# A change to a kernel

A Trainium2 kernel in Tile. Each change is traced through the code before it is run; then its result is given, and at the end why.

## The inputs

From the reference program:

~~~python
D_MODEL = 2048
BATCH = 1
SEQ = 256
DEPTH = 1
D_MIX = D_MODEL
D_LRU = D_MIX // 2
D_RET = D_MIX - D_LRU
LRU_BLOCKS = 8
LRU_BLOCK_W = D_LRU // LRU_BLOCKS
CONV_W = 4
LRU_C = 8.0
RET_HEADS = 8
RET_HD = D_RET // RET_HEADS
CHUNK = 128
ROPE_BASE = 10000.0
D_FF = ((8 * D_MODEL + 3 * 256 - 1) // (3 * 256)) * 256
EPS = 1e-6
SPLITS = (D_LRU, 2 * D_LRU, 2 * D_LRU + D_RET, 2 * D_LRU + 2 * D_RET, 2 * D_LRU + 3 * D_RET)
D_IN = 2 * D_LRU + 4 * D_RET
kernel_name = "hymba_rglru_retention_hybrid"
_drawn_inputs = setup_inputs
def setup_inputs(seed: int = 0) -> dict:
    key = jax.random.key(seed)
    ks = jax.random.split(key, 20)
    f32 = jnp.float32
    def nrm(k, shape, scale):
        return jax.random.normal(k, shape, f32) * scale
    u = jax.random.uniform(ks[8], (DEPTH, D_LRU), f32, 0.9, 0.999)
    s = u ** (1.0 / LRU_C)
    lru_lambda = jnp.log(s) - jnp.log1p(-s)
    return {
        "x": nrm(ks[0], (BATCH, SEQ, D_MODEL), 1.0),
        "ln1_w": 1.0 + nrm(ks[1], (DEPTH, D_MODEL), 0.02),
        "w_in": nrm(ks[2], (DEPTH, D_MODEL, D_IN), D_MODEL ** -0.5),
        "conv_w": nrm(ks[3], (DEPTH, CONV_W, D_LRU), CONV_W ** -0.5),
        "conv_b": nrm(ks[4], (DEPTH, D_LRU), 0.01),
        "gate_a_w": nrm(ks[5], (DEPTH, LRU_BLOCKS, LRU_BLOCK_W, LRU_BLOCK_W), LRU_BLOCK_W ** -0.5),
        "gate_a_b": nrm(ks[6], (DEPTH, D_LRU), 0.01),
        "gate_x_w": nrm(ks[7], (DEPTH, LRU_BLOCKS, LRU_BLOCK_W, LRU_BLOCK_W), LRU_BLOCK_W ** -0.5),
        "gate_x_b": nrm(ks[9], (DEPTH, D_LRU), 0.01),
        "lru_lambda": lru_lambda,
        "ret_gn_w": 1.0 + nrm(ks[10], (DEPTH, D_RET), 0.02),
        "w_out": nrm(ks[11], (DEPTH, D_MIX, D_MODEL), D_MIX ** -0.5),
        "ln2_w": 1.0 + nrm(ks[12], (DEPTH, D_MODEL), 0.02),
        "w_ffn_gate": nrm(ks[13], (DEPTH, D_MODEL, D_FF), D_MODEL ** -0.5),
        "w_ffn_up": nrm(ks[14], (DEPTH, D_MODEL, D_FF), D_MODEL ** -0.5),
        "w_ffn_down": nrm(ks[15], (DEPTH, D_FF, D_MODEL), D_FF ** -0.5),
        "final_norm_w": 1.0 + nrm(ks[16], (D_MODEL,), 0.02),
    }
def setup_inputs(seed=0):
    import zlib
    import numpy as np
    out = dict(_drawn_inputs(seed))
    spreads = {}
    factors = {'ln1_w': 2.929,
     'conv_b': 9.048,
     'gate_a_b': 64.0,
     'gate_x_b': 64.0,
     'ret_gn_w': 6.952,
     'ln2_w': 4.275,
     'final_norm_w': 8.456}
    for name, (base, spread) in spreads.items():
        noise = np.random.default_rng([zlib.crc32(name.encode()), seed]).standard_normal(out[name].shape)
        drawn = base * np.exp(spread * noise) if base else spread * noise
        out[name] = __import__('jax').numpy.asarray(drawn.astype(out[name].dtype))
    for name, factor in factors.items():
        out[name] = (out[name] * factor).astype(out[name].dtype)
    return out
~~~

## The kernel

This version passes the check below. Parts that the changes do not touch are left out, as marked.

~~~python
import math
from contextlib import ExitStack
import concourse.bass as bass
import concourse.tile as tile
from concourse import mybir
from concourse._compat import with_exitstack
F32 = mybir.dt.float32
F32R = mybir.dt.float32r
AF = mybir.ActivationFunctionType
ALU = mybir.AluOpType
PSUM = bass.MemoryType.PSUM
P = 128
D = 2048
S = 256
KT = D // P
DFF = 5632
FT = DFF // P
NLRU = 8
NH = 8
EPS = 1e-6
TINY = 1e-30
C_LN1, C_LN2, C_CW, C_CB, C_BA, C_BX, C_LAM, C_GN = 0, 16, 32, 64, 72, 80, 88, 96
N_SMALL = 104
SUMMED = ((), (4, 5), (2, 3), (1, 2, 3)) + ((0, 1, 2, 3),) * 9
SUMMED_OUT, SUMMED_FFN = (4, 5), (0, 1, 2, 3)
PLAIN = ((4, 5, 6, 7, 0, 1, 2, 3),) * 2 + (tuple(range(8)),) * 11
STEPS = ("pppspppspp", "ppspdpsdpp", "pdpsdpspspp", "pspsdpsdpsdp") + ("psdhsdhsdhsdhp",) * 8 + ("psdpsdpsddp",)
EARLY_DOWN = (0, 1, 2)
SUMMED_DOWN = (9, 12, 15, 17, 19), (5, 7, 9, 11, 13, 15, 17)
ORDER_DOWN = (3, 4, 0, 5, 6, 1, 7, 8, 2) + tuple(range(9, 22)), tuple(range(22))
@with_exitstack
def tile_hymba_layer(ctx: ExitStack, tc: tile.TileContext, A: dict, out: bass.AP):
    nc = tc.nc
    v, act, pool, pe = nc.vector, nc.scalar, nc.gpsimd, nc.tensor
    cpool = ctx.enter_context(tc.tile_pool(name="consts", bufs=1))
    apool = ctx.enter_context(tc.tile_pool(name="acts", bufs=60))
    rpool = ctx.enter_context(tc.tile_pool(name="raw", bufs=6))
    wpool = ctx.enter_context(tc.tile_pool(name="split", bufs=4))
    early = ctx.enter_context(ExitStack())
    xpool = early.enter_context(tc.tile_pool(name="resid", bufs=8))
    epool = early.enter_context(tc.tile_pool(name="conv", bufs=2))
    tpool = early.enter_context(tc.tile_pool(name="tmp", bufs=6))
    late, resid, more, turn_of = [], [xpool], [], [0]
    extra = ExitStack()
    pmm = ctx.enter_context(tc.tile_pool(name="pmm", bufs=4, space=PSUM))
    paux = ctx.enter_context(tc.tile_pool(name="paux", bufs=4, space=PSUM))
    counter = [0]
    def nm(s):
        counter[0] += 1
        return f"{s}_{counter[0]}"
    def act_tile(name, dt=F32):
        return apool.tile([P, 512], dt, tag="act", name=nm(name))
    def res_tile(name, dt=F32):
        return resid[0].tile([P, 512], dt, tag="xh", name=nm(name))
    def split_tiles():
        turn_of[0] += 1
        pool_ = more[1] if more and turn_of[0] % 3 == 0 else wpool
        return [pool_.tile([P, 1024], F32R, tag=g, name=nm(g)) for g in ("wh", "wl")]
    def raw_tile(brief=False):
        pool_ = more[0] if more and brief else rpool
        return pool_.tile([P, 1024], F32, tag="raw", name=nm("raw"))
    def late_tile(name, dt=F32):
        return late[0].tile([P, 512], dt, tag="late", name=nm(name))
    def tmp(name):
        return tpool.tile([P, S], F32, tag="tmp", name=nm(name))
    def bank(name):
        return pmm.tile([P, 512], F32, tag="mm", name=nm(name))
    def aux(name):
        return paux.tile([P, 512], F32, tag="aux", name=nm(name))
    xt = []
    for i in range(KT // 2):
        xt.append(xpool.tile([P, 512], F32, tag="xh", name=f"x_{i}"))
    small = cpool.tile([P, N_SMALL], F32, name="small")
    def xs(k):
        return xt[k // 2][:, (k % 2) * S : (k % 2) * S + S]
    ident = cpool.tile([P, P], F32, name="ident")
    ones = cpool.tile([P, P], F32, name="ones")
    eps_t = cpool.tile([P, 1], F32, name="eps_t")
    v.memset(ones, 1.0)
    v.memset(eps_t, EPS)
    warm = cpool.tile([P, 1], F32, name="warm")
    act.activation(out=warm, in_=eps_t, func=AF.Tanh)
    ps_warm = aux("warm")
    for _ in range(9):
        pe.matmul(ps_warm[:, :P], ones, ones, start=True, stop=True)
    def col(c):
        return small[:, c : c + 1]
    def split(dst_h, dst_l, src):
        act.copy(out=dst_h, in_=src)
        v.tensor_tensor(out=dst_l, in0=src, in1=dst_h.bitcast(F32), op=ALU.subtract)
    class Unit:
        n_loads = 2
        def __init__(self, src, pieces=1, before=None, after=None):
            self.src, self.pieces, self.before, self.after = src, pieces, before, after
            self.h, self.l = [], []
        def load(self, j):
            raw = raw_tile()
            h, l = split_tiles()
            n = 1024 // self.pieces
            for p in range(self.pieces):
                o = p * n
                nc.sync.dma_start(out=raw[:, o : o + n], in_=self.src[:, j * 1024 + o : j * 1024 + o + n])
                if self.before:
                    self.before(j * self.pieces + p)
            for p in range(self.pieces):
                o = p * n
                split(h[:, o : o + n], l[:, o : o + n], raw[:, o : o + n])
                if self.after:
                    self.after(j * self.pieces + p)
            self.h.append(h)
            self.l.append(l)
        def part(self, k, w, c0, cw):
            o = k * w + c0
            j, o = o // 1024, o % 1024
            return self.h[j][:, o : o + cw], self.l[j][:, o : o + cw]
    halfway = []
    program = []
    def mm_fm1(ps, wh, wl, hl, first, last):
        pe.matmul(ps, wh, hl[:, :S], start=first, stop=False)
        pe.matmul(ps, wh, hl[:, S:], start=False, stop=False)
        pe.matmul(ps, wl, hl[:, :S], start=False, stop=last)
    def mm_tm(ps, hl, t, wh, wl, first, last):
        if isinstance(hl, tuple):
            h, l, o = hl
            ah, al = h[:, o + t * P : o + t * P + P], l[:, o + t * P : o + t * P + P]
        else:
            ah, al = hl[:, t * P : t * P + P], hl[:, S + t * P : S + t * P + P]
        pe.matmul(ps, ah, wh, start=first, stop=False)
        pe.matmul(ps, ah, wl, start=False, stop=False)
        pe.matmul(ps, al, wh, start=False, stop=last)
    def halves(ps, dst):
        act.copy(out=dst, in_=ps[:, S : 2 * S])
        v.tensor_tensor(out=dst, in0=ps[:, :S], in1=dst, op=ALU.add)
    def fm_tile(unit, acts, order, post, room=bank):
        def run():
            ps = room("fm")
            for n in range(0, len(order), 2):
                if n == 8 and halfway:
                    halfway.pop()()
                two = [(*unit.part(k, P, 0, P), acts[k]) for k in order[n : n + 2]]
                for i, (wh, _, hl) in enumerate(two):
                    pe.matmul(ps, wh, hl, start=n + i == 0, stop=False)
                for i, (_, wl, hl) in enumerate(two):
                    pe.matmul(ps[:, :S], wl, hl[:, :S], start=False, stop=n + i == len(order) - 1)
            post(ps)
        program.append(([unit], run))
    def tm_block(units, acts, post, together=1, split=()):
        pieces = [(0, 0, 512)] + [(1, c0, cw) for c0, cw in split or [(0, 512)]]
        ps = {}
        def mm(unit, i, k, piece):
            t, c0, cw = piece
            wh, wl = unit.part(k, 512, c0, cw)
            first, last = i == 0 and k == 0, i == len(units) - 1 and k == 3
            mm_tm(ps[piece][:, c0 : c0 + cw], acts(4 * i + k), t, wh, wl, first, last)
        def chunk(first, group):
            def run():
# ... lines 157 to 172 left out
        for i in range(n):
            program.append(([units[i]], chunk(i, [units[i]])))
        program.append((units[n:], chunk(n, units[n:])))
    later = []
    def defer(steps, f):
        later.append([steps, f])
    def tick():
        due = []
        for e in later:
            e[0] -= 1
        due = [e for e in later if e[0] <= 0]
        for e in due:
            later.remove(e)
        for e in due:
            e[1]()
    def rsqrt_small(dst, var, scale, n):
        t0 = cpool.tile([P, n], F32, name=nm("rs0"))
        t1 = cpool.tile([P, n], F32, name=nm("rs1"))
        act.activation(out=t1, in_=var, func=AF.Sqrt, scale=scale, bias=eps_t)
        v.tensor_scalar(out=t0, in0=var, scalar1=scale, scalar2=EPS, op0=ALU.mult, op1=ALU.add)
        v.reciprocal(out=t1, in_=t1)
        v.tensor_tensor(out=t0, in0=t0, in1=t1, op=ALU.mult)
        v.tensor_tensor(out=t0, in0=t0, in1=t1, op=ALU.mult)
        v.tensor_scalar(out=t0, in0=t0, scalar1=-0.5, scalar2=1.5, op0=ALU.mult, op1=ALU.add)
        v.tensor_tensor(out=dst, in0=t0, in1=t1, op=ALU.mult)
    def rms_scale(sumsq, r_tok, r_bc, then=None):
        ps = aux("rms")
        for t in range(2):
            pe.matmul(ps[:, 2 * t : 2 * t + 2], sumsq[:, t * P : t * P + P], ones[:, 0:2], start=True, stop=True)
        rsqrt_small(r_tok, ps[:, 0:4:2], 1.0 / D, 2)
        dg = tmp("diag")
        for t in range(2):
            v.tensor_scalar(
                out=dg[:, t * P : t * P + P], in0=ident, scalar1=r_tok[:, t : t + 1], scalar2=None, op0=ALU.mult
            )
        def spread():
            ps2 = aux("rmsb")
            pe.matmul(ps2[:, :S], ones, dg, start=True, stop=True)
            act.copy(out=r_bc, in_=ps2[:, :S])
            if then:
                then()
        halfway.append(spread)
    r1_tok = cpool.tile([P, 2], F32, name="r1_tok")
    r1 = cpool.tile([P, S], F32, name="r1")
    r2_tok = cpool.tile([P, 2], F32, name="r2_tok")
    sumsq = cpool.tile([P, 512], F32, name="sumsq")
    u = [None] * KT
    def make_u(k):
        hl = act_tile("u", F32R)
        act.activation(out=hl[:, :S], in_=xs(k), func=AF.Copy, scale=col(C_LN1 + k))
        v.scalar_tensor_tensor(
            out=hl[:, S:], in0=xs(k), scalar=col(C_LN1 + k), in1=hl[:, :S].bitcast(F32),
            op0=ALU.mult, op1=ALU.subtract,
        )
        u[k] = hl
    def squares():
        for i in range(KT // 2):
            sq = act_tile("sq") if i else sumsq
            act.activation(out=sq, in_=xt[i], func=AF.Square)
            if i:
                pool.tensor_tensor(out=sumsq, in0=sumsq, in1=sq, op=ALU.add)
        pool.tensor_tensor(out=sumsq[:, :S], in0=sumsq[:, :S], in1=sumsq[:, S:], op=ALU.add)
    gw = [None] * 4
    c2 = cpool.tile([P, NLRU], F32, name="c2")
    xcs = [None] * NLRU
    xc = [None] * 4
    tt = [None] * 4
    iu = [None] * 4
    hs = [None] * 4
    def pair(lst, n, name):
        if lst[n // 2] is None:
            lst[n // 2] = act_tile(name)
        return lst[n // 2][:, (n % 2) * S : (n % 2) * S + S]
    def load_gates():
        for i in range(4):
            raw = act_tile("gw")
            nc.sync.dma_start(out=raw, in_=A["gates"][i])
            gw[i] = (act_tile("gh", F32R), act_tile("gl", F32R))
            split(gw[i][0], gw[i][1], raw)
    def lru_decay():
        lam = small[:, C_LAM : C_LAM + NLRU]
        n8 = [P, NLRU]
        al, e, q, s, p = (cpool.tile(n8, F32, name=nm("lam")) for _ in range(5))
        v.scalar_tensor_tensor(out=al, in0=lam, scalar=-1.0, in1=lam, op0=ALU.mult, op1=ALU.max)
        act.activation(out=e, in_=al, func=AF.Tanh, scale=1.0 / 16.0)
        v.tensor_scalar(out=q, in0=e, scalar1=1.0, scalar2=None, op0=ALU.add)
        v.reciprocal(out=q, in_=q)
# ... lines 260 to 273 left out
    def lru_in(n, ps):
        xe = epool.tile([P, 260], F32, tag="xe", name=nm("xe"))
# ... lines 276 to 279 left out
        c = pair(xc, n, "xc")
        act.activation(out=c, in_=xe[:, 0:S], func=AF.Identity, scale=col(C_CW + n), bias=col(C_CB + n))
        for tap in range(1, 4):
            v.scalar_tensor_tensor(
# ... lines 284 to 287 left out
    def lru_gate(n):
        c = pair(xc, n, "xc")
        ps = aux("gate")
# ... lines 291 to 293 left out
        r, i = tmp("r"), tmp("i")
        act.activation(out=r, in_=ps[:, :S], func=AF.Sigmoid, bias=col(C_BA + n))
        act.activation(out=i, in_=ps[:, S:], func=AF.Sigmoid, bias=col(C_BX + n))
        t = pair(tt, n, "tt")
        act.activation(out=t, in_=r, func=AF.Tanh, scale=c2[:, n : n + 1])
        v.tensor_scalar(out=t, in0=t, scalar1=TINY, scalar2=None, op0=ALU.max)
        pool.tensor_tensor(out=pair(iu, n, "iu"), in0=i, in1=c, op=ALU.mult)
    root = [None] * 4
    def lru_roots():
        for i in range(4):
            root[i] = act_tile("root")
            act.activation(out=root[i], in_=tt[i], func=AF.Sqrt)
    def lru_scan(n):
        t, s = pair(tt, n, "tt"), pair(root, n, "root")
        p, a, b = tmp("p"), tmp("a"), tmp("b")
        v.scalar_tensor_tensor(out=p, in0=t, scalar=1.0, in1=s, op0=ALU.add, op1=ALU.mult)
        v.reciprocal(out=p, in_=p)
        v.scalar_tensor_tensor(out=a, in0=t, scalar=1.0, in1=s, op0=ALU.subtract, op1=ALU.mult)
        v.scalar_tensor_tensor(out=a, in0=a, scalar=-1.0, in1=p, op0=ALU.mult, op1=ALU.mult)
        act.activation(out=b, in_=s, func=AF.Square)
        v.tensor_tensor(out=b, in0=b, in1=t, op=ALU.add)
        v.tensor_tensor(out=b, in0=b, in1=p, op=ALU.mult)
        v.tensor_tensor(out=b, in0=b, in1=pair(iu, n, "iu"), op=ALU.mult)
        v.tensor_tensor_scan(out=pair(hs, n, "hs"), data0=a, data1=b, initial=0.0, op0=ALU.mult, op1=ALU.add)
    y, yf = [None] * (KT // 2), [None] * (KT // 2)
    def y_half(k):
        if k % 2 == 0:
            yf[k // 2] = act_tile("yf")
        return yf[k // 2][:, (k % 2) * S : (k % 2) * S + S]
    def y_done(k):
        if k % 2:
            y[k // 2] = Left(yf[k // 2], k // 2 in SUMMED_OUT)
    def lru_out(n, ps):
        g, q = tmp("g"), tmp("q")
        halves(ps, g)
        v.tensor_tensor(out=g, in0=g, in1=r1, op=ALU.mult)
        act.activation(out=q, in_=g, func=AF.Square, scale=math.sqrt(0.044715))
        v.scalar_tensor_tensor(out=q, in0=q, scalar=1.0, in1=g, op0=ALU.add, op1=ALU.mult)
        act.activation(out=q, in_=q, func=AF.Tanh, scale=math.sqrt(2.0 / math.pi))
        v.scalar_tensor_tensor(out=g, in0=q, scalar=1.0, in1=g, op0=ALU.add, op1=ALU.mult)
        v.scalar_tensor_tensor(
            out=y_half(n), in0=g, scalar=0.5, in1=pair(hs, n, "hs"), op0=ALU.mult, op1=ALU.mult
        )
        y_done(n)
        cb, t = divmod(n, 2)
        htok[cb, t] = res_tile("htok")
        nc.sync.dma_start(out=htok[cb, t], in_=A["x_tok"][t * P : t * P + P, cb * 512 : cb * 512 + 512])
    trig = [None]
    cr = cpool.tile([P, S], F32, name="cr")
    sr = cpool.tile([P, S], F32, name="sr")
    decay = [None] * NH
    qk = {}
    vv = [None] * 4
    sg = [None] * 4
    oo = [None] * 4
    def load_ret():
        for h in range(NH):
            decay[h] = act_tile("decay")
            pool.dma_start(out=decay[h][:, :384], in_=A["decay"][h])
    def rope_tables():
        pool.tensor_tensor(out=cr, in0=trig[0][:, :S], in1=r1, op=ALU.mult)
        pool.tensor_tensor(out=sr, in0=trig[0][:, S:], in1=r1, op=ALU.mult)
    half = {}
    def qk_half(which, j, e, ps):
        t = tmp("qk")
        halves(ps, t)
        half[(which, j, e)] = t
        if e == 1:
            a, b = half.pop((which, j, 0)), t
            o = act_tile("rope")
            m, n = tmp("m"), tmp("n")
            pool.tensor_tensor(out=m, in0=b, in1=sr, op=ALU.mult)
            pool.tensor_tensor(out=n, in0=a, in1=sr, op=ALU.mult)
            v.tensor_tensor(out=a, in0=a, in1=cr, op=ALU.mult)
            v.tensor_tensor(out=b, in0=b, in1=cr, op=ALU.mult)
            for g in range(2):
                rows, cs = slice(64 * g, 64 * g + 64), slice(S * g, S * g + S)
# ... lines 371 to 373 left out
    def v_out(c, t, ps):
        vv[2 * t + c] = act_tile("v")
        act.activation(out=vv[2 * t + c], in_=ps, func=AF.Copy, scale=r1_tok[:, t : t + 1])
    def rg_out(c, t, ps):
        g, s = act_tile("rg"), act_tile("sg")
        act.activation(out=g, in_=ps, func=AF.Copy, scale=r1_tok[:, t : t + 1])
        act.activation(out=s, in_=g, func=AF.Tanh, scale=0.5)
        v.scalar_tensor_tensor(out=s, in0=s, scalar=1.0, in1=g, op0=ALU.add, op1=ALU.mult)
        sg[2 * t + c] = s
    def head(h):
        cs = slice(S * (h % 2), S * (h % 2) + S)
        q, k = qk[("q", h // 2)][:, cs], qk[("k", h // 2)][:, cs]
        ps = aux("sc")
# ... lines 387 to 390 left out
        def pv():
# ... lines 392 to 397 left out
            for t in range(2):
# ... lines 399 to 401 left out
                st = epool.tile([P, 6], F32, tag="st", name=nm("st"))
# ... lines 403 to 405 left out
    mv = cpool.tile([P, 16, 2], F32, name="mv")
    gr = cpool.tile([P, 16], F32, name="gr")
    gnh = cpool.tile([P, NH], F32, name="gnh")
    gm = cpool.tile([P, 16], F32, name="gm")
    def group_norm(c):
# ... lines 411 to 413 left out
        for t in range(2):
            o = oo[2 * t + c]
            for h in range(4):
                n = 8 * c + 4 * t + h
                oh = o[:, h * P : h * P + P]
                act.activation(out=oh, in_=oh, func=AF.Identity, scale=gr[:, n : n + 1], bias=gm[:, n : n + 1])
            v.tensor_tensor(out=o, in0=o, in1=sg[2 * t + c], op=ALU.mult)
        if c == 0:
            v.tensor_scalar(out=gnh, in0=small[:, C_GN : C_GN + NH], scalar1=0.5, scalar2=None, op0=ALU.mult)
    def ret_y(h):
        ps = aux("yt")
        for t in range(2):
            o = oo[2 * t + h // 4][:, (h % 4) * P : (h % 4) * P + P]
            pe.transpose(ps[:, t * P : t * P + P], o, ident)
        act.activation(out=y_half(NLRU + h), in_=ps[:, :S], func=AF.Copy, scale=gnh[:, h : h + 1])
        y_done(NLRU + h)
    hh = [None] * (KT // 2)
    htok = {}
    class Left:
        names = ("a11", "a21", "a12", "a22", "s1", "s2", "s3", "s4")
        def __init__(self, f, sums):
            self.h, self.l = [act_tile("ah", F32R)], [act_tile("al", F32R)]
            split(self.h[0], self.l[0], f)
            if sums:
                a11, a21, a12, a22 = (f[:, n * P : n * P + P] for n in range(4))
                g = act_tile("s")
                s1, s2, s3, s4 = (g[:, n * P : n * P + P] for n in range(4))
                v.tensor_tensor(out=s1, in0=a22, in1=a21, op=ALU.subtract)
                v.tensor_tensor(out=s2, in0=a11, in1=s1, op=ALU.add)
                v.tensor_tensor(out=s3, in0=a11, in1=a21, op=ALU.subtract)
                v.tensor_tensor(out=s4, in0=a12, in1=s2, op=ALU.subtract)
                self.h.append(act_tile("sh", F32R))
                self.l.append(act_tile("sl", F32R))
                split(self.h[1], self.l[1], g)
        def __getitem__(self, which):
            n = self.names.index(which)
            o = n % 4 * P
            return self.h[n // 4][:, o : o + P], self.l[n // 4][:, o : o + P]
    sq2 = cpool.tile([P, 2, 4], F32, name="sq2")
    v2 = cpool.tile([P, 2], F32, name="v2")
    turns = []
    kept = nc.dram_tensor("kept_rows", (4, 2, P, 512), F32, kind="Internal").ap()
    def out_post(d):
        def turn(p):
            pt, f = room(d)("ht"), act_tile("hf")
            for c in range(2):
                for t in range(2):
                    h = htok[p // 2, t][:, (p % 2) * S + c * P : (p % 2) * S + c * P + P]
                    pe.transpose(pt[:, c * S + t * P : c * S + t * P + P], h, ident)
            for c in range(2):
                cs = slice(c * S, c * S + S)
                act.activation(out=f[:, cs], in_=pt[:, cs], func=AF.Copy, scale=col(C_LN2 + 2 * p + c))
            hh[p] = Left(f, p in SUMMED_FFN)
        def post(c, ps):
            cb, t = 2 * d + int(c[2]) - 1, int(c[1]) - 1
            h = htok[cb, t]
            v.tensor_tensor(out=h, in0=ps, in1=h, op=ALU.add)
            act.activation(out=act_tile("junk"), in_=h, func=AF.Square, accum_out=sq2[:, t, cb : cb + 1])
            act.dma_start(out=kept[cb, t], in_=h)
            if t:
                turns.extend(lambda p=p: turn(p) for p in (2 * cb, 2 * cb + 1))
            if (cb, t) == (3, 1):
                v.tensor_reduce(out=v2, in_=sq2, axis=mybir.AxisListType.X, op=ALU.add)
                rsqrt_small(r2_tok, v2, 1.0 / D, 2)
        return post
    NB = DFF // 512
    ff = [None] * (FT // 2)
    class Quad:
        n_loads = 2
        def __init__(self, src, sums, before=None):
            self.src, self.sums, self.before = src, sums, before
            self.parts = {}
            self.apart = self.brief = False
        def cut(self, names, raw):
            if self.apart:
                for n, name in enumerate(names):
                    self.parts[name] = act_tile("bh", F32R), act_tile("bl", F32R)
                    split(*self.parts[name], raw[:, n * 512 : n * 512 + 512])
                return
            h, l = split_tiles()
            split(h, l, raw)
            for n, name in enumerate(names):
                self.parts[name] = h[:, n * 512 : n * 512 + 512], l[:, n * 512 : n * 512 + 512]
        def load(self, half):
            r = raw_tile(self.brief and half == 1)
            nc.sync.dma_start(out=r, in_=self.src[:, half * 1024 : half * 1024 + 1024])
            if half == 0 and self.before:
# ... lines 501 to 513 left out
        def add(self, r):
            b11, b12, b22, b21 = self.ra[:, :512], self.ra[:, 512:], r[:, :512], r[:, 512:]
            for dst, a, b in ((b11, b11, b12), (b12, b12, b22), (b22, b11, b22), (b21, b22, b21)):
                v.tensor_tensor(out=dst, in0=a, in1=b, op=ALU.add)
    EIGHT = (
# ... lines 519 to 521 left out
    LAST = tuple(e for c in ("c11", "c21", "c12", "c22") for e in EIGHT if e[0] == c)
    SEVEN = (
        ("p1", "a11", "b11"), ("c11", "a12", "b21"), ("c12", "s4", "b22"),
        ("p5", "s1", "t1"), ("p6", "s2", "t2"), ("p7", "s3", "t3"), ("c21", "a22", "t4"),
    )
    DIRECT = ("c11", "a12", "b21"), ("c21", "a22", "t4"), ("c12", "s4", "b22")
    def room(m):
        return (aux, bank)[m % 2]
    def three(p, left, right, first, last, onto=False):
        (ah, al), (bh, bl) = left, right
        pe.matmul(p, ah, bh, start=first, stop=False, skip_group_check=onto)
        pe.matmul(p, ah, bl, start=False, stop=False, skip_group_check=onto)
        pe.matmul(p, al, bh, start=False, stop=last, skip_group_check=onto)
    def block(index, quads, lefts, post, ps, tail, early={}, ordered=False):
        n = len(quads) - 2
        todo = []
# ... lines 538 to 547 left out
        at = [0]
        onto = {e[0] for e in EIGHT} if any(isinstance(q, Direct) for q in quads) else ()
        def step(i):
            def run():
                while at[0] < len(todo) and todo[at[0]][0] == i:
                    m, (_, c, a, b, c0, cw, *q) = at[0], todo[at[0]]
                    first = firsts[c] == m and c not in onto
                    if first:
                        ps[c] = room(index + (c[0] == "p" or len(c) > 3))(c)
                    q = q[0] if q else i
                    right = tuple(t[:, c0 : c0 + cw] for t in quads[q].parts[b])
# ... lines 559 to 566 left out
        for i in range(n):
            program.append(([quads[i]], step(i)))
            if i in hooks[ordered]:
                program.append(([], hooks[ordered][i]))
        def end():
            with tc.manual_schedule(engines={nc.tensor.engine}) if ordered else ExitStack():
                step(n)()
        program.append((quads[n:], end))
    class Shared(Quad):
        hl = None, None
# ... lines 577 to 596 left out
        def __init__(self, shared):
            super().__init__(shared.src, True)
            self.shared = shared
        def load(self, half):
            r = raw_tile(True)
            nc.sync.dma_start(out=r, in_=self.src[:, 1024:2048])
            self.cut(("b22", "b21"), r)
            self.parts["t4"] = self.shared.parts["t4"]
    class HalfOf:
        n_loads = 1
        def __init__(self, quad, half):
            self.quad, self.half = quad, half
        def load(self, j):
            self.quad.load(self.half)
    class Block:
        def __init__(self, index, src, lefts, post, steps, summed, before=None):
            self.index, self.src, self.lefts, self.post, self.steps = index, src, lefts, post, steps
            self.summed = summed
            self.shared = [Shared(src(i), True, before and (lambda i=i: before(i))) for i in self.summed]
            self.ps = {}
        def share(self, m):
            left, right, last = self.lefts[self.summed[m]], self.shared[m].parts, m == len(self.summed) - 1
            ps = self.ps
            for c, a, b in (("c11", "a11", "b11"), ("c22", "s1", "t1"), ("c21", "s3", "t3"), ("c12", "s2", "t2")):
                if m == 0:
                    ps[c] = room(self.index)(c)
                three(ps[c], left[a], right[b], m == 0, last)
            if not last:
                return
            p1, p, q = (act_tile(x) for x in ("p1", "p", "q"))
            act.copy(out=p1, in_=ps["c11"])
            v.tensor_tensor(out=p, in0=ps["c12"], in1=p1, op=ALU.subtract)
            v.tensor_tensor(out=q, in0=p, in1=ps["c22"], op=ALU.subtract)
            act.copy(out=ps["c12"], in_=q)
            v.tensor_tensor(out=ps["c22"], in0=q, in1=ps["c21"], op=ALU.subtract)
            v.tensor_tensor(out=ps["c21"], in0=ps["c21"], in1=p, op=ALU.subtract)
        def direct(self, m, quad):
            for c, a, b in DIRECT:
                three(self.ps[c], self.lefts[self.summed[m]][a], quad.parts[b], False, False, True)
        def plain(self, i, quad, first, last, some=slice(None)):
            ps, onto, seen = self.ps, bool(self.summed), set()
            for n, (c, a, b) in enumerate((LAST if last else EIGHT)[some]):
                if first and n == 4:
                    while turns:
                        turns.pop(0)()
                start = c not in ps
                if start:
                    ps[c] = room(self.index)(c)
                stop = last and c in seen
                three(ps[c], self.lefts[i][a], quad.parts[b], start, stop, onto)
                seen.add(c)
                if stop:
                    self.post(c, ps[c])
        def put(self, after):
            plain = [i for i in PLAIN[self.index] if i not in self.summed]
            for k, kind in enumerate(self.steps):
                if kind == "p":
                    i, n = plain.pop(0), len(plain)
                    quad = Quad(self.src(i), False)
                    quad.brief = n == 0
                    run = lambda i=i, quad=quad, k=k, n=n: self.plain(i, quad, k == 0, n == 0)
                elif kind == "h":
                    at = self.steps[:k].count("h") % 2
                    if not at:
                        i = plain.pop(0)
                        whole = Quad(self.src(i), False)
                    quad = HalfOf(whole, at)
                    some = slice(4 * at, 4 * at + 4)
                    run = lambda i=i, quad=whole, some=some: self.plain(i, quad, False, False, some)
                elif kind == "d":
                    m = self.steps[:k].count("d")
                    quad = Direct(self.shared[m])
                    run = lambda m=m, quad=quad: self.direct(m, quad)
                else:
                    m = self.steps[:k].count("s")
                    quad = after.shared[m]
                    run = lambda m=m: after.share(m)
                program.append(([quad], run))
    def ffn_post(j):
        gated = [None, None]
        def turn(b):
            pt = room(j)("ft")
            for c in range(2):
                for t, g in enumerate(gated):
                    o = c * S + t * P
                    pe.transpose(pt[:, o : o + P], g[:, (2 * b + c) * P : (2 * b + c) * P + P], ident)
            ff[2 * j + b] = act_tile("ff")
            act.copy(out=ff[2 * j + b], in_=pt)
        def post(c, ps):
            t = int(c[1]) - 1
            r = r2_tok[:, t : t + 1]
            if c[2] == "1":
                gated[t] = act_tile("gated")
                act.activation(out=gated[t], in_=ps, func=AF.Silu, scale=r)
                return
            v.scalar_tensor_tensor(out=gated[t], in0=ps, scalar=r, in1=gated[t], op0=ALU.mult, op1=ALU.mult)
            if t:
                for b in range(2):
                    if j < NB - 1:
                        turns.append(lambda b=b: turn(b))
                    else:
                        defer(2, lambda b=b: turn(b))
        return post
    fw = [None] * 4
    def load_fw():
        for c in range(4):
            fw[c] = late_tile("fw")
            pool.dma_start(out=fw[c], in_=A["final_norm_w"][c * 512 : c * 512 + 512].partition_broadcast(P))
    ssq = cpool.tile([P, 2, 5], F32, name="ssq")
    pre = cpool.tile([P, 2], F32, name="pre")
    m3 = cpool.tile([P, 2], F32, name="m3")
    r3 = cpool.tile([P, 2], F32, name="r3")
    rw3 = cpool.tile([P, 2], F32, name="rw3")
    dl = [None] * (FT // 2)
    def make_left(p):
        if dl[p] is None:
            dl[p] = Left(ff[p], p in EARLY_DOWN + SUMMED_DOWN[0] + SUMMED_DOWN[1])
    def down_block(d, ahead):
        ps = {} if d else ahead.ps
        def tile_of(c):
            return 2 * d + int(c[2]) - 1, int(c[1]) - 1
        def into(c, a, b=None, op=ALU.add):
            h = htok[tile_of(c)]
            t = a
            if b is not None:
                t = act_tile("part")
                v.tensor_tensor(out=t, in0=a, in1=b, op=ALU.subtract)
            v.tensor_tensor(out=h, in0=h, in1=t, op=op)
            return t
        def post(c):
            if c == "p1":
                ps["a1"] = act_tile("part")
                act.copy(out=ps["a1"], in_=ps[c])
                into("c11", ps["a1"])
            elif c == "p7":
                n = act_tile("n")
                v.tensor_tensor(out=n, in0=ps["p6"], in1=ps["a1"], op=ALU.subtract)
                into("c12", n, ps["p5"])
                m = into("c21", n, ps["p7"], ALU.subtract)
                into("c22", m, ps["p5"])
            elif c[0] == "c":
                cb, t = tile_of(c)
                if d and c[:3] == "c22":
                    c0 = S * (c == "c22b")
                    down_post(cb, t, c0, S, ps[c][:, c0 : c0 + S])
                else:
                    h = htok[cb, t]
                    v.tensor_tensor(out=h, in0=ps[c], in1=h, op=ALU.add)
                    down_post(cb, t, 0, 512)
        n = FT // 2
        quads = []
        for i in ORDER_DOWN[d]:
            if d == 0 and i in EARLY_DOWN:
                quads.append(Direct(ahead.shared[EARLY_DOWN.index(i)]))
            else:
                quads.append(Quad(A["w_down"][d * n + i], i in SUMMED_DOWN[d], lambda i=i: make_left(i)))
            quads[-1].pair = i
        if d:
            quads[-1].apart = quads[-2].apart = True
        tail = [("c11", 0, 512), ("c12", 0, 512), ("c21", 0, 512)]
        def half_over():
            h = htok[3, 1][:, S:]
            act.copy(out=h, in_=ps["c22"][:, S:])
            v.tensor_tensor(out=ps["c22b"][:, S:], in0=ps["c22b"][:, S:], in1=h, op=ALU.add)
        early = {}
        if d:
            early["c22"] = lambda: v.tensor_tensor(out=ps["c22"], in0=ps["c22"], in1=htok[3, 1], op=ALU.add)
            early["c22b"] = half_over
            tail[:0] = [("c22b", S, S, slice(0, 1))]
            tail += [("c22", 0, S), ("c22b", S, S, slice(1, 4))]
        else:
            tail.append(("c22", 0, 512))
        block(NB + 2 + d, quads, dl, post, ps, tail, early=early, ordered=d == 1)
    def down_post(cb, t, c0, cw, src=None):
        h = htok[(cb, t)][:, c0 : c0 + cw]
        src = h if src is None else src
        f = fw[cb][:, c0 : c0 + cw]
        n = cb + (c0 > 0)
        j = act_tile("junk")
        act.activation(out=j[:, :cw], in_=src, func=AF.Square, accum_out=ssq[:, t, n : n + 1])
        p = pre[:, t : t + 1]
        if cb < 3:
            if cb < 2:
                defer(13 + 2 * cb + t, lambda: v.tensor_tensor(out=h, in0=h, in1=f, op=ALU.mult))
                return
            pool.tensor_tensor(out=h, in0=h, in1=f, op=ALU.mult)
            if cb == 2:
                if t == 0:
                    act.activation(out=warm, in_=ssq[:, t, n : n + 1], func=AF.Sqrt)
                v.tensor_reduce(out=p, in_=ssq[:, t, :3], axis=mybir.AxisListType.X, op=ALU.add)
                v.tensor_scalar(out=p, in0=p, scalar1=1.0 / D, scalar2=EPS, op0=ALU.mult, op1=ALU.add)
            return
        if c0 + cw < 512:
            v.tensor_scalar(out=p, in0=ssq[:, t, n : n + 1], scalar1=1.0 / D, scalar2=p, op0=ALU.mult, op1=ALU.add)
            v.tensor_tensor(out=h, in0=src, in1=f, op=ALU.mult)
            return
        q, r, w = ssq[:, t, n : n + 1], r3[:, t : t + 1], m3[:, t : t + 1]
        act.activation(out=r, in_=q, func=AF.Sqrt, scale=1.0 / D, bias=p)
        v.tensor_scalar(out=w, in0=q, scalar1=1.0 / D, scalar2=p, op0=ALU.mult, op1=ALU.add)
        v.tensor_tensor(out=h, in0=src, in1=f, op=ALU.mult)
        v.reciprocal(out=r, in_=r)
        v.tensor_scalar(out=w, in0=w, scalar1=-0.5, scalar2=r, op0=ALU.mult, op1=ALU.mult)
        v.tensor_scalar(out=w, in0=w, scalar1=r, scalar2=1.5, op0=ALU.mult, op1=ALU.add)
        rw = rw3[:, t : t + 1]
        pool.tensor_tensor(out=rw, in0=r, in1=w, op=ALU.mult)
        rows = out[t * P : t * P + P, :]
        for c in (0, 1, 3, 2):
            z = htok[(c, t)]
            if c == 1:
                act.activation(out=z, in_=z, func=AF.Copy, scale=rw)
            elif c == 2 and t:
                v.tensor_scalar(out=z[:, :S], in0=z[:, :S], scalar1=r, scalar2=w, op0=ALU.mult, op1=ALU.mult)
                act.activation(out=z[:, S:], in_=z[:, S:], func=AF.Copy, scale=rw)
            else:
                e = pool if c == 2 else v
                e.tensor_scalar(out=z, in0=z, scalar1=r, scalar2=w, op0=ALU.mult, op1=ALU.mult)
            (act if c % 2 and t else nc.sync).dma_start(out=rows[:, c * 512 : c * 512 + 512], in_=z)
    def load_x(k):
        if k == 0:
            nc.sync.dma_start(out=small, in_=A["small"])
        if k < 2:
            nc.sync.dma_start(out=xt[0][:, k * S : k * S + S], in_=A["x"][0][:, k * S : k * S + S])
        elif k % 2 == 0:
            nc.sync.dma_start(out=xt[k // 2], in_=A["x"][k // 2])
    v0 = [
        Unit(A["w_v"][i], 2, lambda k, i=i: load_x(4 * i + k), lambda k, i=i: make_u(4 * i + k)) for i in range(4)
    ]
    def v0_out(t, ps, c0, cw):
        vv[2 * t] = act_tile("v")
        act.copy(out=vv[2 * t], in_=ps)
        if t == 0:
            return
        nc.sync.dma_start(out=ident, in_=A["ident"])
        squares()
        defer(2, load_gates)
        defer(3, lambda: halfway.append(lambda: rms_scale(sumsq[:, :S], r1_tok, r1, then)))
    def then():
        for t in range(2):
            pool.tensor_scalar(out=vv[2 * t], in0=vv[2 * t], scalar1=r1_tok[:, t : t + 1], scalar2=None, op0=ALU.mult)
        defer(2, lru_decay)
        trig[0] = act_tile("trig")
        nc.sync.dma_start(out=trig[0], in_=A["trig"])
    tm_block(v0, lambda k: u[k], v0_out)
    for n in range(NLRU):
        def post(ps, n=n):
            defer(max(1, 4 - n), lambda: lru_in(n, ps))
            defer(max(9, 12 - n), lambda: lru_gate(n))
            if n == NLRU - 1:
                defer(10, lru_roots)
                for m in range(NLRU):
                    defer((12, 15, 18, 20, 22, 24, 26, 28)[m], lambda m=m: lru_scan(m))
        fm_tile(Unit(A["w_lx"][n]), u, range(KT), post, room=aux if n in (2, 3, 6, 7) else bank)
    first = [True]
    for which in ("k", "q"):
        for j in range(4):
            for e in range(2):
                def post(ps, which=which, j=j, e=e):
                    if first[0]:
                        rope_tables()
                        first[0] = False
                    if (which, j, e) == ("q", 1, 0):
                        load_ret()
                    qk_half(which, j, e, ps)
                fm_tile(Unit(A["w_" + which][2 * j + e]), u, range(KT), post)
    tm_block([Unit(A["w_v"][4 + i]) for i in range(4)], lambda k: u[k], lambda t, ps, c0, cw: v_out(1, t, ps))
    for c in range(2):
        def post(t, ps, c0, cw, c=c):
            rg_out(c, t, ps)
            if t == 1:
                defer(2, lambda: group_norm(c))
                for h in range(4):
                    defer(4 + h // 2, lambda h=h: ret_y(4 * c + h))
        tm_block([Unit(A["w_rg"][4 * c + i]) for i in range(4)], lambda k: u[k], post)
    head_at = len(program) - 8
    for n in range(NLRU):
        fm_tile(Unit(A["w_lg"][n]), u, range(KT), lambda ps, n=n: lru_out(n, ps))
    def swap():
        early.close()
        more.append(extra.enter_context(tc.tile_pool(name="raw2", bufs=2)))
        more.append(extra.enter_context(tc.tile_pool(name="split2", bufs=2)))
    def stop_more():
        more.clear()
    def swap_back():
        extra.close()
        late.append(ctx.enter_context(tc.tile_pool(name="late", bufs=4)))
        resid[0] = ctx.enter_context(tc.tile_pool(name="resid2", bufs=8))
        for key in [(cb, t) for cb in range(4) for t in range(2)]:
            htok[key] = res_tile("htok")
            pool.dma_start(out=htok[key], in_=kept[key])
        load_fw()
    hooks = {0: {9: stop_more, 12: swap_back}, 1: {}}
    blocks = [Block(d, lambda i, d=d: A["w_out"][8 * d + i], y, out_post(d), STEPS[d], SUMMED[d]) for d in range(2)]
    blocks += [
        Block(2 + j, lambda i, j=j: A["w_gu"][8 * j + i], hh, ffn_post(j), STEPS[2 + j], SUMMED[2 + j])
        for j in range(NB)
    ]
    down = Block(NB + 2, lambda i: A["w_down"][i], dl, None, "", EARLY_DOWN, make_left)
    for b, after in zip(blocks, blocks[1:] + [down]):
        if b.index == 3:
            program.append(([], swap))
        b.put(after)
    for d in range(2):
        down_block(d, down)
    AHEAD = 3
    loads = [(un, j) for units, _ in program for un in units for j in range(un.n_loads)]
    done, need = 0, 0
    for step, (units, run) in enumerate(program):
        need += sum(un.n_loads for un in units)
        while done < min(len(loads), need + AHEAD):
# ... lines 906 to 914 left out
def _fm(w, np):
    k, n = w.shape
    return w.reshape(k // P, P, n // P, P).transpose(2, 1, 0, 3).reshape(n // P, P, k)
def _tm(w, np):
    k, n = w.shape
    a = w.reshape(k // 512, 4, P, n // 512, 512).transpose(3, 0, 2, 1, 4)
    return a.reshape(n // 512 * (k // 512), P, 2048)
def _sides(w):
    k, n = w.shape
    a = w.reshape(k, n // 1024, 2, 512)
    return (a[:, :, e].reshape(k, n // 2) for e in range(2))
def _quads(left, right, np):
    k, n = left.shape
    a, b = (w.reshape(k // 256, 2, P, n // 512, 512).transpose(3, 0, 1, 2, 4) for w in (left, right))
    q = np.stack([a[:, :, 0], b[:, :, 0], b[:, :, 1], a[:, :, 1]], axis=3)
    return q.reshape(n // 512 * (k // 256), P, 2048)
def _rope_order(np):
    idx = []
    for j in range(NH // 2):
        for e in range(2):
            for h in (2 * j, 2 * j + 1):
                idx.extend(range(h * P + 64 * e, h * P + 64 * e + 64))
    return np.array(idx)
def kernel(**inputs):
# ... lines 939 to 946 left out
    def cols(a):
        return a.reshape(-1, P).T
# ... lines 949 to 983 left out
    for name, a in arrays.items():
        a = np.ascontiguousarray(a)
        feed[f"in_{name}"] = a
        aps[name] = nc.dram_tensor(f"in_{name}", a.shape, mybir.dt.from_np(a.dtype), kind="ExternalInput").ap()
    out = nc.dram_tensor("out", (S, D), F32, kind="ExternalOutput").ap()
# ... lines 989 to 993 left out
~~~

## The check

Each version is built for the chip and then run in the instruction-level simulator with its race detector on. The run must end, and the outputs must be finite and agree with the reference within bounds. A version can fail by a data race, a semaphore race, a deadlock, NaN or inf, wrong values, a read of memory that it has not written, or a refusal by the build. The simulator fills memory that was never written with NaN and refuses most reads of bytes that still belong to an earlier tile. Tile gives a tile its slot at its first write; tiles of one tag take their slots in the order in which the code first writes them, while other ready work may be reordered; a deadlock over slots is found when the kernel is built.

## Change 1, to the kernel above

~~~diff
--- before.py
+++ after.py
@@ -33,7 +33,8 @@
     nc = tc.nc
     v, act, pool, pe = nc.vector, nc.scalar, nc.gpsimd, nc.tensor
     cpool = ctx.enter_context(tc.tile_pool(name="consts", bufs=1))
-    apool = ctx.enter_context(tc.tile_pool(name="acts", bufs=60))
+    apool = ctx.enter_context(tc.tile_pool(name="acts", bufs=57))
+    bpool = ctx.enter_context(tc.tile_pool(name="brief", bufs=5))
     rpool = ctx.enter_context(tc.tile_pool(name="raw", bufs=6))
     wpool = ctx.enter_context(tc.tile_pool(name="split", bufs=4))
     early = ctx.enter_context(ExitStack())
@@ -50,6 +51,8 @@
         return f"{s}_{counter[0]}"
     def act_tile(name, dt=F32):
         return apool.tile([P, 512], dt, tag="act", name=nm(name))
+    def brief_tile(name, dt=F32):
+        return bpool.tile([P, 512], dt, tag="brief", name=nm(name))
     def res_tile(name, dt=F32):
         return resid[0].tile([P, 512], dt, tag="xh", name=nm(name))
     def split_tiles():
@@ -215,7 +218,7 @@
     r1_tok = cpool.tile([P, 2], F32, name="r1_tok")
     r1 = cpool.tile([P, S], F32, name="r1")
     r2_tok = cpool.tile([P, 2], F32, name="r2_tok")
-    sumsq = cpool.tile([P, 512], F32, name="sumsq")
+    sumsq = act_tile("sumsq")
     u = [None] * KT
     def make_u(k):
         hl = act_tile("u", F32R)
@@ -339,8 +342,8 @@
         htok[cb, t] = res_tile("htok")
         nc.sync.dma_start(out=htok[cb, t], in_=A["x_tok"][t * P : t * P + P, cb * 512 : cb * 512 + 512])
     trig = [None]
-    cr = cpool.tile([P, S], F32, name="cr")
-    sr = cpool.tile([P, S], F32, name="sr")
+    turned = act_tile("turned")
+    cr, sr = turned[:, :S], turned[:, S:]
     decay = [None] * NH
     qk = {}
     vv = [None] * 4
@@ -436,7 +439,7 @@
             split(self.h[0], self.l[0], f)
             if sums:
                 a11, a21, a12, a22 = (f[:, n * P : n * P + P] for n in range(4))
-                g = act_tile("s")
+                g = brief_tile("s")
                 s1, s2, s3, s4 = (g[:, n * P : n * P + P] for n in range(4))
                 v.tensor_tensor(out=s1, in0=a22, in1=a21, op=ALU.subtract)
                 v.tensor_tensor(out=s2, in0=a11, in1=s1, op=ALU.add)
@@ -468,7 +471,7 @@
             cb, t = 2 * d + int(c[2]) - 1, int(c[1]) - 1
             h = htok[cb, t]
             v.tensor_tensor(out=h, in0=ps, in1=h, op=ALU.add)
-            act.activation(out=act_tile("junk"), in_=h, func=AF.Square, accum_out=sq2[:, t, cb : cb + 1])
+            act.activation(out=brief_tile("junk"), in_=h, func=AF.Square, accum_out=sq2[:, t, cb : cb + 1])
             act.dma_start(out=kept[cb, t], in_=h)
             if t:
                 turns.extend(lambda p=p: turn(p) for p in (2 * cb, 2 * cb + 1))
@@ -623,7 +626,7 @@
                 three(ps[c], left[a], right[b], m == 0, last)
             if not last:
                 return
-            p1, p, q = (act_tile(x) for x in ("p1", "p", "q"))
+            p1, p, q = (brief_tile(x) for x in ("p1", "p", "q"))
             act.copy(out=p1, in_=ps["c11"])
             v.tensor_tensor(out=p, in0=ps["c12"], in1=p1, op=ALU.subtract)
             v.tensor_tensor(out=q, in0=p, in1=ps["c22"], op=ALU.subtract)
@@ -686,7 +689,7 @@
             t = int(c[1]) - 1
             r = r2_tok[:, t : t + 1]
             if c[2] == "1":
-                gated[t] = act_tile("gated")
+                gated[t] = brief_tile("gated")
                 act.activation(out=gated[t], in_=ps, func=AF.Silu, scale=r)
                 return
             v.scalar_tensor_tensor(out=gated[t], in0=ps, scalar=r, in1=gated[t], op0=ALU.mult, op1=ALU.mult)
@@ -719,17 +722,17 @@
             h = htok[tile_of(c)]
             t = a
             if b is not None:
-                t = act_tile("part")
+                t = brief_tile("part")
                 v.tensor_tensor(out=t, in0=a, in1=b, op=ALU.subtract)
             v.tensor_tensor(out=h, in0=h, in1=t, op=op)
             return t
         def post(c):
             if c == "p1":
-                ps["a1"] = act_tile("part")
+                ps["a1"] = brief_tile("part")
                 act.copy(out=ps["a1"], in_=ps[c])
                 into("c11", ps["a1"])
             elif c == "p7":
-                n = act_tile("n")
+                n = brief_tile("n")
                 v.tensor_tensor(out=n, in0=ps["p6"], in1=ps["a1"], op=ALU.subtract)
                 into("c12", n, ps["p5"])
                 m = into("c21", n, ps["p7"], ALU.subtract)
@@ -772,7 +775,7 @@
         src = h if src is None else src
         f = fw[cb][:, c0 : c0 + cw]
         n = cb + (c0 > 0)
-        j = act_tile("junk")
+        j = brief_tile("junk")
         act.activation(out=j[:, :cw], in_=src, func=AF.Square, accum_out=ssq[:, t, n : n + 1])
         p = pre[:, t : t + 1]
         if cb < 3:
~~~

### Trace

1. Hunks in order.
 - Pools: "acts" goes from 60 to 57 slots, and a new pool "brief" has 5 slots of [128,512] fp32, 2 KiB per partition each.
 - `brief_tile` is a helper with tag "brief".
 - `sumsq` moves from consts to tag "act".
 - `cr`, `sr` become the halves of one act tile, `turned`.
 - `Left`'s `g` (name "s") moves to brief.
 - The `out_post` junk moves to brief.
 - `share`'s `p1, p, q` move to brief.
 - `gated` moves to brief.
 - The `into` part, `a1` and `n` move to brief.
 - The `down_post` junk moves to brief.

2. Space. Acts fall by 3 x 2048 = 6144 bytes and brief adds 5 x 2048 = 10240. Consts lose 2048 for `sumsq` and 1024 each for `cr` and `sr`, 4096 in all. The net change is 0 bytes per partition, so the build has no new reason to run out of room.

3. `sumsq` and its names. `sq = act_tile("sq") if i else sumsq` makes the Square of `xt[0]` its first write, before `pool.tensor_tensor(out=sumsq, in0=sumsq, in1=sq...)`. Its last read is the matmul in `rms_scale`. At that time acts hold 16 `u`, 2 `vv`, 7 `sq` at most, and 12 gate tiles, which is far under 57.

4. `turned`. Both halves are written by `rope_tables` at the first k post. The readers are the products in `qk_half`; part of that function is left out, but `out=m, in0=b, in1=sr` and its siblings are shown. GpSimd touches SBUF only. The operands are [128,256] slices, as before.

5. Could the early phase overfill 57 acts? Near the last q tile the count is 16 `u`, 2 `vv`, about 12 of `tt`/`iu`/`root`, 1 `hs`, 8 `decay`, 8 rope and 1 `turned`, about 48. `head`, `lru_in` and `lru_gate` are partly left out, so a few tiles may be missing. No fault appears here from the printed lines.

6. Brief, 5 slots. `p1, p, q` are three tiles, and q is last read by `out=ps["c22"], in0=q`. `gated` is two tiles, freed by `turn`, which the next block's first step pops. The out-block junk has no reader. In the down blocks, `a1` lives until `n` is made, then come `n` and up to two parts. At most about four are live together, and none of these holders waits on a later brief tile. However, `s` is freed only after `split(self.h[1], self.l[1], g)`, so it depends on act slots for `sh` and `sl`.

7. Acts in the last FFN block. `hh` holds 8 x 2 + 4 x 2 = 24, `ff[0..19]` has at most 20, and early `dl` tiles replace `ff` while the plain steps free `hh`. The first early Left gives about 24 + 17 + 8 + 4 = 53: 17 of `ff`, and 8 for the `t4` pairs of this block's four `Shared` quads. Later ones come after `hh[4]` is finished; `make_left(1)` comes in code order before `direct(0)`, the last use of `hh[0]`, but `direct(0)` waits for none of its tiles. This fits 57.

8. Acts in down block 0: which Left tiles must outlive it? `down_block` runs for d = 0 and 1 on the same `dl`, and d = 1 uses every pair through `tuple(range(22))`. So each `ah` and `al` made in d = 0 stays: 22 x 2 = 44. The `sh`/`sl` of `SUMMED_DOWN[1]` = (5, 7, 9, 11, 13, 15, 17) are read in d = 1 through `SEVEN`'s s1..s4, so 7 x 2 = 14 stay. Together that is 58, one more than 57. With 60 slots it fitted.

9. Hand run toward the end of d = 0. `ORDER_DOWN[0]` ends 9, 10, ..., 21. The sums of 0, 1, 2 are used by Direct in d = 0, and those of 12 finish at step 12, so both are gone.
 - Before `make_left(19)`: `dl[0..18]` 38, `ff[19..21]` 3, d = 1 sums 14. That is 55.
 - `ah(19)`, `al(19)`: 57, full.
 - `s` takes a brief slot; once s1..s4 are computed `ff[19]` frees: 56.
 - `sh(19)`: 57, full.
 - `sl(19)`: needs a 58th slot.

 Who could free one? `ff[20]` and `ff[21]` free only after `ah(20)`, `al(20)` and later tiles, which are first written after `sl(19)` in the same tag. The 40 `ah`/`al` tiles and the 14 sums need their d = 1 reads. `sh(19)` needs step 19, which itself reads `sl(19)`.

10. Can d = 1 work be pulled ahead to free `ah(0)`? With index 13, `room(self.index)` in `share` puts d = 0's c outputs in `bank`, and `room(index + (c[0] == "p" ...))` puts p1, p5, p6, p7 in `aux`, four banks each. Pair 19 is the last summed pair, so the p group is incomplete without it and keeps all four aux banks. The c group keeps all four pmm banks until the tail with 20 and 21. For d = 1, index 14 puts its c outputs in `aux` and its p outputs and `c22b` in `bank`. Neither pool has a free bank, so no d = 1 matmul can start and no Left tile is released. `block` and `step` are partly left out, but the allocation line and the post that reads `ps["p6"]` and `ps["p7"]` are shown.

11. Resolving the count against the passing 60. After Left(19) the old count was 40 + 2 + 14 + 2 = 58. `ah(20)` and `al(20)` gave 60, then `ff[20]` freed to 59, and `ah(21)` gave 60. Step 19 then released its two sum tiles, `al(21)` fitted, and the count fell to 58. That left two slots for the d = 0 parts. The old size was nearly exact. The moved brief tiles were transient and did not make up this standing 58.

12. Weighing. Names, operands and total space hold. The cycle is `sl(19)` waits for an act slot, the slots wait for d = 1's matmuls, those wait for PSUM banks, and the banks wait for step 19, which waits for `sl(19)`. It does not depend on timing, since 58 standing tiles exceed 57 under any order. Forecast: a slot deadlock, found when the kernel is built.

Verdict before the run: it deadlocks (chance of passing: 4 in 100).

### Result

The version deadlocked.

~~~text
DeadlockException: Deadlock detected!
Tile sl_1931_9035 (needed by I-9037, InstTensorTensor from kernel.py::93) is waiting for a slot of tag 'act' of pool 'acts' (bufs=57); all of that tag's slots are held by ah_1646_7831, ah_1678_7968, ah_1700_8066, ah_1728_8188, ah_1736_8213, ah_1753_8303, ah_1764_8352, ah_1775_8407, ah_1786_8456, ah_1797_8511, ah_1812_8572, ah_1820_8597, ah_1835_8647, ah_1850_8708, ah_1861_8757, ah_1881_8826, ah_1896_8887, ah_1904_8927, ah_1919_8985, ah_1927_9025, al_1647_7832, al_1679_7969, al_1701_8067, al_1729_8189, al_1737_8214, al_1754_8304, al_1765_8353, al_1776_8408, al_1787_8457, al_1798_8512, al_1813_8 [cut]
Tile raw_1962_9172 (needed by I-9173, InstDMACopy from kernel.py::502) is waiting for a slot of tag 'raw' of pool 'raw' (bufs=6); all of that tag's slots are held by raw_1926_9023, raw_1934_9063, raw_1941_9081, raw_1946_9115, raw_1949_9121, raw_1959_9166.
If the tiles on a line above must be live at the same time, raise bufs= for their tag or give some of them another tag.
  line 992, in kernel: with tile.TileContext(nc, schedule_with_timeline_sim=True) as tc:
~~~

## Trying a fix

Steps 8 to 10 found it: `sl_1931_9035` is `sl(19)`, the 58th tile on bufs=57. `raw_1962_9172` queues behind. `al(21)` raises the need to 59: 44 `ah`/`al`, 14 sums, `ff[21]`. Two slots move from brief to acts, keeping total space.

~~~diff
--- before.py
+++ after.py
@@ -34,6 +34,6 @@
     v, act, pool, pe = nc.vector, nc.scalar, nc.gpsimd, nc.tensor
     cpool = ctx.enter_context(tc.tile_pool(name="consts", bufs=1))
-    apool = ctx.enter_context(tc.tile_pool(name="acts", bufs=57))
-    bpool = ctx.enter_context(tc.tile_pool(name="brief", bufs=5))
+    apool = ctx.enter_context(tc.tile_pool(name="acts", bufs=59))
+    bpool = ctx.enter_context(tc.tile_pool(name="brief", bufs=3))
     rpool = ctx.enter_context(tc.tile_pool(name="raw", bufs=6))
     wpool = ctx.enter_context(tc.tile_pool(name="split", bufs=4))
~~~

At 59 slots `sl(19)` fits, step 19 frees its two sums, and `al(21)` takes the last slot. The space total is unchanged. The risk is brief at three: `p1`, `p`, `q` fill it exactly, two `gated` leave one for `s`, and the closing parts free in turn, since no holder waits on a later brief tile. Exact fits and left-out lines leave some doubt, but a pass is likely. Chance of passing: 85 in 100.

The patched version deadlocked.

~~~text
DeadlockException: Deadlock detected!
Tile bl_1933_9039 (needed by I-9041, InstTensorTensor from kernel.py::93) is waiting for a slot of tag 'act' of pool 'acts' (bufs=59); all of that tag's slots are held by ah_1646_7831, ah_1678_7968, ah_1700_8066, ah_1728_8188, ah_1736_8213, ah_1753_8303, ah_1764_8352, ah_1775_8407, ah_1786_8456, ah_1797_8511, ah_1812_8572, ah_1820_8597, ah_1835_8647, ah_1850_8708, ah_1861_8757, ah_1881_8826, ah_1896_8887, ah_1904_8927, ah_1919_8985, ah_1927_9025, al_1647_7832, al_1679_7969, al_1701_8067, al_1729_8189, al_1737_8214, al_1754_8304, al_1765_8353, al_1776_8408, al_1787_8457, al_1798_8512, al_1813_8 [cut]
Tile raw_1962_9172 (needed by I-9173, InstDMACopy from kernel.py::502) is waiting for a slot of tag 'raw' of pool 'raw' (bufs=6); all of that tag's slots are held by raw_1926_9023, raw_1934_9063, raw_1941_9081, raw_1946_9115, raw_1949_9121, raw_1959_9166.
[cut]
~~~

### A second try, on top of the first

The first cause was right, but its patch fell short: `sl(19)` now fits, and the wait is `bl_1933_9039`. Names count upward, so 1932 and 1933 follow `sl_1931` and precede `raw_1934`; likely a left-out line of `load` takes a `bh`/`bl` pair from acts for a summed quad. The trace missed this pair. The visible part of the cut list shows 20 `ah`. Recounted: 40 `ah`/`al`, `ff[20]` and `ff[21]`, 14 sums kept for d = 1, `sh(19)` and `sl(19)` make 58; `bh` and `bl` make 60. Step 19 needs both before it frees anything. `raw_1962` waits behind it. The repair supplies the sixtieth act slot, taken from brief because its tiles release in turn through two.

~~~diff
--- before.py
+++ after.py
@@ -34,6 +34,6 @@
     v, act, pool, pe = nc.vector, nc.scalar, nc.gpsimd, nc.tensor
     cpool = ctx.enter_context(tc.tile_pool(name="consts", bufs=1))
-    apool = ctx.enter_context(tc.tile_pool(name="acts", bufs=59))
-    bpool = ctx.enter_context(tc.tile_pool(name="brief", bufs=3))
+    apool = ctx.enter_context(tc.tile_pool(name="acts", bufs=60))
+    bpool = ctx.enter_context(tc.tile_pool(name="brief", bufs=2))
     rpool = ctx.enter_context(tc.tile_pool(name="raw", bufs=6))
     wpool = ctx.enter_context(tc.tile_pool(name="split", bufs=4))
~~~

With 60 slots `bl` fits, step 19 frees its sums and likely the `bh`/`bl` pair, and pairs 20 and 21 then peak at 59. Space is unchanged. Two brief slots suffice: `p1` ends before `q`, `a1` before the parts. Two `gated` tiles may hold up an `s`, but their transposes need only a PSUM bank, not that `s`. The left-out lines keep some risk; a pass is likely. Chance of passing: 83 in 100.

The patched version passed the check.

The pass confirms that 60 act and two brief slots suffice here; it was not run on a chip. It cures the shortage by giving `acts` back all three slots that the change took; the brief pool stays, with two of its five slots. The first try took the 59 at `al(21)` for the largest need, which was false: pair 19 needs a 60th slot for `bl`, so `al(21)` was never reached. "No holder waits on a later brief tile" was false: writing `p` frees `p1`. The second message names `bl` in `acts`; `bh` and the left-out line that makes the pair are inferred.

## Why change 1 failed

By the check's description, a tile takes its slot at its first write, and tiles of one tag are first written in code order. So where no release can come first, a tag needs a slot for every tile then live and for each tile still to be written before that release. At pair 19 the Lefts and sums kept for down block 1, `ff[20]`, `ff[21]`, `sh(19)` and `sl(19)` make 58 tiles, and step 19 also needs `bl` and its likely `bh`. Before the change, `bufs=60` for `acts` covered that need; 57 did not reach `sl(19)`.

On a chip. The build stops while the instructions are being ordered, so no program exists and nothing reaches a chip.

The trace in hindsight. The forecast was right, and steps 8 and 9 decided it.

Step 6 has two false parts. The first is "freed by `turn`, which the next block's first step pops". For `j = NB - 1` the code uses `defer(2, lambda b=b: turn(b))` instead. The second is "none of these holders waits on a later brief tile": `p1` is freed by the write of `p`, and `a1` by the write of `n`. Neither part mattered: the patched version passes with two brief slots.

Step 11's 60-slot recount is short. It goes from 58 straight to `ah(20)` and `al(20)`, while the second message puts a `bl` tile in acts before them. With its likely `bh`, the count reaches 60 at pair 19, so `ah(20)` had to wait for step 19 to release its tiles.

Step 5 rested partly on left-out lines and sampled only the last q tile; ordering reached pair 19, so the early phase did not stop it. Step 10 rested on the partly left-out `block` and `step`, and the messages do not show the banks.

To carry over. When a shared tag loses slots, recount its tiles where the most must be live at once: those kept for later, here the Lefts that down block 1 reuses, those not yet consumed, and every tile that the next step needs before it can release any. Moving away transient tiles that are not live there does not lower that count.
